# A change to a kernel

A Trainium2 kernel in Tile. Each change is traced through the code before it is run; then its result is given, and at the end why.

## The inputs

From the reference program:

~~~python
D_MODEL = 1024
BATCH = 1
SEQ = 1024
DEPTH = 1
DEC_BATCH = 1
DEC_SEQ = 32
PAST_LEN = 512
CHUNK = 64
C_CONV = D_MODEL // 2
CONV_WIDTH = 31
N_HEADS = 8
HEAD_DIM = 64
D_ATTN = N_HEADS * HEAD_DIM
D_FF = 4 * D_MODEL
Q_BLOCK = 128
LN_EPS = 1e-5
ATTN_SCALE = HEAD_DIM ** -0.5
NEG_INF = -1e30
DN_ALPHA = (2 * DEPTH) ** 0.25
DN_BETA = (8 * DEPTH) ** -0.25
OFF_GLU = 0
OFF_Q = OFF_GLU + 2 * C_CONV
OFF_K = OFF_Q + D_ATTN
OFF_V = OFF_K + D_ATTN
OFF_F = OFF_V + D_ATTN
OFF_G = OFF_F + N_HEADS
D_IN = OFF_G + 2 * D_MODEL
kernel_name = "conformer_conv_fox_gated_hybrid_step"
_drawn_inputs = setup_inputs
def setup_inputs(seed: int = 0) -> dict:
    key = jax.random.key(seed)
    ks = jax.random.split(key, 24)
    f32 = jnp.float32
    def nrm(k, shape, scale):
        return jax.random.normal(k, shape, f32) * scale
    return {
        "x_prompt": nrm(ks[0], (BATCH, SEQ, D_MODEL), 1.0),
        "x_sample": nrm(ks[1], (DEC_BATCH, DEC_SEQ, D_MODEL), 1.0),
        "cache_conv": nrm(ks[2], (DEPTH, DEC_BATCH, CONV_WIDTH - 1, C_CONV), 0.5),
        "cache_k": nrm(ks[3], (DEPTH, DEC_BATCH, PAST_LEN, N_HEADS, HEAD_DIM), 1.0),
        "cache_v": nrm(ks[4], (DEPTH, DEC_BATCH, PAST_LEN, N_HEADS, HEAD_DIM), 1.0),
        "cache_logf": jax.nn.log_sigmoid(3.0 + nrm(ks[5], (DEPTH, DEC_BATCH, PAST_LEN, N_HEADS), 1.0)),
        "w_in": nrm(ks[6], (DEPTH, D_MODEL, D_IN), D_MODEL ** -0.5),
        "b_f": 3.0 + nrm(ks[7], (DEPTH, N_HEADS), 0.5),
        "w_dw": nrm(ks[8], (DEPTH, CONV_WIDTH, C_CONV), CONV_WIDTH ** -0.5),
        "b_dw": nrm(ks[9], (DEPTH, C_CONV), 0.02),
        "ln_conv_g": 1.0 + nrm(ks[10], (DEPTH, C_CONV), 0.02),
        "ln_conv_b": nrm(ks[11], (DEPTH, C_CONV), 0.02),
        "w_conv_out": nrm(ks[12], (DEPTH, C_CONV, D_MODEL), C_CONV ** -0.5),
        "w_attn_out": nrm(ks[13], (DEPTH, D_ATTN, D_MODEL), D_ATTN ** -0.5),
        "w_o": nrm(ks[14], (DEPTH, D_MODEL, D_MODEL), DN_BETA * D_MODEL ** -0.5),
        "ln1_g": 1.0 + nrm(ks[15], (DEPTH, D_MODEL), 0.02),
        "ln1_b": nrm(ks[16], (DEPTH, D_MODEL), 0.02),
        "w_up": nrm(ks[17], (DEPTH, D_MODEL, D_FF), D_MODEL ** -0.5),
        "w_down": nrm(ks[18], (DEPTH, D_FF, D_MODEL), DN_BETA * D_FF ** -0.5),
        "ln2_g": 1.0 + nrm(ks[19], (DEPTH, D_MODEL), 0.02),
        "ln2_b": nrm(ks[20], (DEPTH, D_MODEL), 0.02),
    }
def setup_inputs(seed=0):
    import zlib
    import numpy as np
    out = dict(_drawn_inputs(seed))
    spreads = {}
    factors = {'cache_logf': 54.624,
     'b_dw': 8.0,
     'ln_conv_g': 23.718,
     'ln_conv_b': 24.564,
     'ln1_g': 2.745,
     'ln1_b': 2.741,
     'ln2_g': 8.194,
     'ln2_b': 8.374,
     'cache_k': 3.655}
    for name, (base, spread) in spreads.items():
        noise = np.random.default_rng([zlib.crc32(name.encode()), seed]).standard_normal(out[name].shape)
        drawn = base * np.exp(spread * noise) if base else spread * noise
        out[name] = __import__('jax').numpy.asarray(drawn.astype(out[name].dtype))
    for name, factor in factors.items():
        out[name] = (out[name] * factor).astype(out[name].dtype)
    return out
~~~

## The kernel

This version passes the check below. Parts that the changes do not touch are left out, as marked.

~~~python
from itertools import chain
from contextlib import ExitStack, contextmanager
import numpy as np
import concourse.bass as bass
from concourse import mybir
from concourse._compat import with_exitstack
F32 = mybir.dt.float32
F32R = mybir.dt.float32r
BF16 = mybir.dt.bfloat16
AF = mybir.ActivationFunctionType
ALU = mybir.AluOpType
AX = mybir.AxisListType
PSUM = bass.MemoryType.PSUM
P = 128
D = 1024
SEQ = 1024
DEC = 32
T = SEQ + DEC
NCH = 3
CH = T // NCH
# ... lines 21 to 26 left out
DH = 64
D_FF = 4096
EPS = 1e-5
ALPHA = 2.0 ** 0.25
BIG = 1e30
KD = D // P
# ... lines 33 to 35 left out
CC = NC // 3
NT = SEQ // P
FB = 4
NFB = D_FF // P // FB
RW = 1040
# ... lines 41 to 46 left out
LAG = 1000
# ... lines 48 to 62 left out
RDVE = ((0, 1), (2,))
TAIL = (352, 352, 352)
CB = T // 4
NB = 4
GROUPS = ((0, 2), (1,), (3,))
ORDER = (0, 2, 1, 3)
NPL = 3
PAIRS = (*range(4, 16), 3)
NKB = 6
# ... lines 72 to 78 left out
class Issue:
    def __init__(self, nc):
        self.nc = nc
        self.t = dict.fromkeys(("pe", "act", "dve", "pool", "dma"), 0.0)
        self.at, self.free, self.last = {}, {}, {}
        self.background = []
        self.filler, self.quota = [], 0.0
        self.always = lambda: None
# ... lines 87 to 104 left out
        e, by = self.at.get(self.key(ap), (0.0, eng))
# ... lines 106 to 126 left out
    def add(self, gen, group):
        s = [gen, ("pe", 0), group]
        self.background.append(s)
        return s
    def finish(self, last):
        for s in list(self.background):
            if last in self.background and s[2] == last[2]:
                while s[1] is not None:
                    s[1] = next(s[0], None)
# ... lines 136 to 140 left out
    def drain(self):
        while self.background:
            s = min(self.background, key=lambda s: max(self.due(s[1]), self.t["dve"] + SLACK))
            s[1] = next(s[0], None)
            if s[1] is None:
                self.background.remove(s)
    def pick(self, n, bias=0.0):
        pool, dve = (max(self.t[e], self.t["pe"] - 500) for e in ("pool", "dve"))
        return "pool" if pool + n * 1.97 + 150 + bias < dve + n * 1.01 + 80 else "dve"
    def step(self, force=False):
        while self.filler:
# ... lines 152 to 154 left out
            more = next(f[0], False)
            if more is False:
                self.filler.pop(0)
# ... lines 158 to 174 left out
    def dma(self, out, in_):
        self.run("dma", max(450, Issue.size(out) * out.shape[0] * 4 / 360), [out], [in_])
        out, in_ = (t.bitcast(F32) if t.dtype == F32R else t for t in (out, in_))
        self.nc.sync.dma_start(out, in_)
    def mm(self, ps, w, x, start, stop):
        n = self.size(ps)
        self.run("pe", 122 if n == CB else max(107, n / 2.36) if x.dtype != F32 else max(430, n * 1.71), [ps], [w, x])
        self.nc.tensor.matmul(ps, lhsT=w, rhs=x, start=start, stop=stop)
# ... lines 183 to 185 left out
    def act(self, out, in_, func, bias=None, **kw):
        aps = [] if bias is None else [bias]
        self.run("act", self.size(in_) * 0.81 + (62 if self.psum(in_) else 103) + 93 * len(aps),
                 [out] + [v for k, v in kw.items() if k == "accum_out"], [in_] + aps)
        if bias is not None:
            kw["bias"] = bias
        self.nc.scalar.activation(out, in_, func, **kw)
    def cp(self, out, in_):
        self.run("dve", self.size(in_) * (1.01 if self.psum(in_) else 0.51) + 80, [out], [in_])
        self.nc.vector.tensor_copy(out, in_)
    def tt(self, out, a, b, op, eng="dve"):
        n = self.size(out)
        self.run(eng, n * 1.01 + 80 if eng == "dve" else n * 1.97 + 150, [out], [a, b])
        (self.nc.vector if eng == "dve" else self.nc.gpsimd).tensor_tensor(out, a, b, op)
# ... lines 200 to 202 left out
    def stt(self, out, a, s, b, op0, op1):
        self.run("dve", self.size(out) * 1.01 + 140, [out], [a, b])
        self.nc.vector.scalar_tensor_tensor(out, a, s, b, op0, op1)
# ... lines 206 to 208 left out
class Slots:
    def __init__(self, issue, pool):
        self.issue, self.pool, self.used = issue, pool, {}
    def tile(self, shape, dtype, name, tag=None, bufs=1):
        if tag is None:
            return self.pool.tile(shape, dtype, name=name)
        t = self.pool.tile(shape, dtype, name=name, tag=tag, bufs=bufs)
        used = self.used.setdefault(tag, [])
        used.append(t.tensor.name)
        if len(used) > bufs:
            self.issue.free[used[-1]] = self.issue.last.get(used[-1 - bufs], 0.0) + 60
        return t
def col(t, k):
    return t[:, k * P:(k + 1) * P]
def f32(t):
    return t.bitcast(F32)
@with_exitstack
def hybrid_layer(ctx: ExitStack, tc, io):
    nc = tc.nc
    I = Issue(nc)
    dma, mm, act, cp, tt, ts, stt = I.dma, I.mm, I.act, I.cp, I.tt, I.ts, I.stt
    ADD, SUB, MUL, MAX, MIN = ALU.add, ALU.subtract, ALU.mult, ALU.max, ALU.min
    @contextmanager
    def pool(name, **kw):
        with tc.tile_pool(name=name, bufs=1, reuse_waits="tile", **kw) as p:
            yield Slots(I, p)
    ctx.enter_context(tc.manual_schedule(engines={mybir.EngineType.PE, mybir.EngineType.DVE, mybir.EngineType.Activation, mybir.EngineType.Pool}))
    const = ctx.enter_context(pool("const"))
    ring = ctx.enter_context(pool("ring"))
    chunks = [slice(c * CH, (c + 1) * CH) for c in range(NCH)]
    qk_s = {n: tc.dram_tile([H * DH, T], F32, name=f"{n}_s") for n in ("qh", "ql", "kh", "kl")}
# ... lines 240 to 242 left out
    g_s = tc.dram_tile([16, P, T], F32, name="g_s")
    s_s = [tc.dram_tile([NJ, P, T], F32, name=f"s{i}_s") for i in range(2)]
    x1_s = tc.dram_tile([KD, P, T], F32, name="x1_s")
    h_s = [[tc.dram_tile([P, 2, 2, 2, CB], F32, name=f"h{b}_{i}_s") for i in range(7)] for b in range(NKB)]
    hp_s = [tc.dram_tile([P, 2, T], F32, name=f"hp{i}_s") for i in range(4 * (NFB - NKB))]
    o_s = [tc.dram_tile([H * DH, T], F32, name=f"o{i}_s") for i in range(2)]
# ... lines 249 to 254 left out
    def par(name, j):
        return prm[:, PRM[name] + j:PRM[name] + j + 1]
    plan = [io["w_in"][m] for j in range(NJ) for m in (NJ + j, j)]
    plan += [io["w_v"][half, g] for half in range(2) for g in range(2)]
    plan += [io["w_in"][m + j] for j in range(4) for m in (8, 12)]
    plan += [io["w_in"][16 + m] for m in range(16)]
    plan += [io["w_y"][m] for m in range(KD)]
    NWO = len(plan)
    plan += [io["w_o"][m] for m in range(KD)]
    plan += [io["w_o"][m] for _ in range(2) for m in range(0, KD, 2)]
    plan += [io["w_up"][f] for f in range(2 * NPL)]
# ... lines 266 to 273 stand in the diff
            self.engine, self.limit = "dve", NWO + 1
        def load(self):
            i = len(self.raw)
            held["raw"] += 1
            self.raw.append(ring.tile([P, RW // 2], F32, tag="raw", bufs=RAWB, name=f"raw{i}"))
            w = plan[i // 2]
            n = w.shape[1] // 2
            dma(self.raw[i][:, :n], w[:, i % 2 * n:(i % 2 + 1) * n])
        def split(self):
            i = self.halves
# ... lines 284 to 290 stand in the diff
            n = plan[i // 2].shape[1] // 2
            hi, lo = (t[:, i % 2 * n:(i % 2 + 1) * n] for t in self.parts[-1])
            raw = self.raw[i][:, :n]
            act(hi, raw, AF.Copy)
            tt(lo, raw, f32(hi), SUB, self.engine)
            held["raw"] -= 1
        def ahead(self):
            while len(self.raw) < 2 * self.limit and held["raw"] < RAWB:
                self.load()
            while self.halves < len(self.raw) and I.ready(self.raw[self.halves]) <= I.t["pe"] and \
                    (self.halves % 2 or self.halves // 2 in kept or held["parts"] < RB):
                self.split()
                if len(self.raw) < 2 * self.limit:
                    self.load()
        def take(self):
            self.ahead()
            i = self.taken
            while self.halves < 2 * i + 2:
                if len(self.raw) == self.halves:
                    self.load()
                self.split()
            self.taken += 1
            return self.parts[i]
        def drop(self):
            if self.done not in kept:
                held["parts"] -= 1
            self.done += 1
    class Sums:
        def __init__(self, units):
            self.units, self.n, self.raw, self.sums, self.src, self.parts, self.pool = units, -5, {}, {}, {}, {}, None
        def load(self, u, i):
            if u < len(self.units):
                t = ring.tile([P, RW // 2], F32, tag="raw", bufs=RAWB, name=f"sraw{u}_{i}")[:, :512]
                dma(t, self.units[u][i])
                self.raw[u, i] = t
        def total(self, name, u, a, b, op):
            t = self.pool.tile([P, 512], F32, tag="sum", bufs=4, name=f"{name}_{u}")
            tt(t, a, b, op)
            self.sums[name, u] = t
        def step(self):
# ... lines 331 to 333 left out
            if u < len(self.units):
                raw = [self.raw.get((u, i)) for i in range(4)]
                if o == 2:
                    self.total("s1", u, raw[1], raw[3], ADD)
                    self.total("s2", u, self.sums["s1", u], raw[0], SUB)
                if o == 4:
                    self.total("s3", u, raw[0], raw[1], SUB)
                    self.load(u + 1, 0)
                    self.load(u + 1, 1)
                if o == 5:
                    self.total("s4", u, raw[2], self.sums["s2", u], SUB)
                    self.load(u + 1, 2)
                if (n + 5) % 2 == 0:
                    self.tiles = [ring.tile([P, RW], F32R, tag=x, bufs=RB, name=f"s{x}{n + 5}") for x in ("whi", "wlo")]
                m = (n + 5) % 2 * 512
                self.parts[n + 5] = [t[:, m:m + 512] for t in self.tiles]
                self.src[n + 5] = raw[0] if o == 0 else raw[2] if o == 1 else raw[3] if o == 6 else                     self.sums[(0, 0, "s2", "s1", "s3", "s4")[o], u]
                act(self.parts[n + 5][0], self.src[n + 5], AF.Copy)
            if n + 4 in self.parts:
                hi, lo = self.parts[n + 4]
                tt(lo, self.src[n + 4], f32(hi), SUB)
                if (n + 4) % 7 == 6:
                    self.load((n + 4) // 7 + 1, 3)
            return self.parts.pop(n, None)
    W = Weights()
    units = [[io["w_up"][2 * p + i][:, j * 512:j * 512 + 512] for j in range(2) for i in range(2)] for p in PAIRS]
    units += [[io["w_ds"][b, g, :, i, j, :] for j in range(2) for i in range(2)] for b in range(NKB) for g in range(2)]
    S = Sums(units)
    I.always = W.ahead
    def mm3(ps, terms, late=False, low=False):
        order = [(0, i, j) for i in range(len(terms)) for j in range(3)]
        if late:
# ... lines 366 to 369 left out
        for s, (_, i, j) in enumerate(order):
# ... lines 371 to 375 left out
    def dense(ps, terms, late=False):
        for _ in mm3(ps, terms, late):
            I.service()
    xp = ctx.enter_context(pool("x"))
    def row(i, name, dtype=F32R):
        return xp.tile([P, T], dtype, tag=f"x{i}", bufs=1, name=name)
    xh = [row(k, f"xh{k}") for k in range(KD)]
    xl = [row(KD + k, f"xl{k}") for k in range(KD)]
    def on_x(w, c, rows=None):
        return [(col(w[0], k), col(w[1], k), xh[k][:, chunks[c]], xl[k][:, chunks[c]]) for k in range(KD)]
    def gates(tiles, banks, staging, tag, bufs, xh_read=None):
        for m in tiles:
            w = W.take()
            split = xh_read is not None and m == tiles[-1]
            parts = {}
            for c in range(NCH):
                if c not in parts:
                    two = range(c, NCH) if split and c == NCH - 2 else (c,)
                    for b in two:
                        ps = banks(f"g{m}_{b}")[:, :CH]
                        parts[b] = ps, mm3(ps, on_x(w, b), low=len(two) > 1)
                    if len(two) > 1:
                        for b in two:
                            for _ in range(2):
                                next(parts[b][1])
                                yield None
                        xh_read()
                ps, steps = parts[c]
# ... lines 404 to 409 left out
                if c == NCH - 1:
                    W.drop()
                yield None
    with pool("conv") as pv_, pool("a") as pa, pool("pa", space=PSUM) as psa:
        num = [0]
        def bank(name):
            num[0] += 1
            return psa.tile([P, 512], F32, tag="acc", bufs=8, name=f"ps_{name}_{num[0]}")
# ... lines 418 to 450 left out
        ps = bank("warm")[:, :256]
        for _ in range(WARM):
# ... lines 453 to 501 left out
        def conv():
# ... lines 503 to 517 left out
            sums, rstds = [], []
# ... lines 519 to 541 left out
            late = None
            for piece in pieces + [None]:
# ... lines 544 to 550 left out
                if late:
                    c, j, z, s = late
                    stt(z, z, par("lcb", j), s, ADD, MUL)
                    hi, lo = (pv_.tile([P, CC], F32R, tag=x, bufs=4, name=f"{x}{c}_{j}") for x in ("csh", "csl"))
# ... lines 555 to 563 left out
                late = (*piece, y, sg) if piece else None
# ... lines 565 to 620 left out
        for half in range(2):
            ws = [W.take() for g in range(2)]
            for t in range(9):
# ... lines 624 to 639 left out
                hs = slice(4 * half, 4 * half + 4)
# ... lines 641 to 649 left out
        for m in range(4):
            for name in "qk":
                w = W.take()
                for c in range(NCH):
# ... lines 654 to 657 left out
                    hi = pa.tile([P, CH], F32R, tag="qkh", bufs=2, name=f"{name}h_{m}_{c}")
                    act(hi, a, AF.Copy)
                    lo = pa.tile([P, CH], F32R, tag="qkl", bufs=2, name=f"{name}l_{m}_{c}")
                    tt(lo, a, f32(hi), SUB)
                    rows = slice(m * P, (m + 1) * P)
# ... lines 663 to 667 left out
        for _ in gates(range(GA), bank, pa, "sig", 4):
# ... lines 669 to 680 left out
    W.engine = "pool"
    ctx_g = ExitStack()
    pg = ctx_g.enter_context(pool("g", side="right"))
    last_o = [pg.tile([P, T], F32R, name=f"yo{x}3") for x in "hl"]
# ... lines 685 to 689 left out
    with pool("b") as pb, pool("pb", space=PSUM) as psb:
# ... lines 691 to 706 left out
        new = slice(SEQ, T)
        def bbank(name):
            return psb.tile([P, 512], F32, tag="acc", bufs=2, name="ps_" + name)
# ... lines 710 to 750 left out
        def load_cached(g, i):
# ... lines 752 to 754 left out
            hs, hr = slice(2 * g, 2 * g + 2), slice(2 * g * DH, 2 * (g + 1) * DH)
            def heads(t):
                return t.rearrange("p (n x) -> p n x", n=2)
            def rows(name):
# ... lines 759 to 775 left out
            def parts():
# ... lines 777 to 792 left out
        loaded = {}
        def load(n):
            if n == len(units) - 1:
                load_gates(0, pg, 1)
            if n < len(units):
                kind, h = units[n]
# ... lines 799 to 810 left out
        def fold(pv, n, tag, outs, parts=1, into=None):
            at = 0 if into is None else into[0]
# ... lines 813 to 833 left out
        class Rows:
            def __init__(self, ops, h, r, pair):
                self.ops, self.h, self.r, self.pair, self.n = ops, h, r, pair, (r + 1) * P
# ... lines 837 to 853 left out
            def turn(self):
                b = self.r % 2
                self.rest = []
                for g in range(0, self.r + 1, 4):
# ... lines 858 to 867 left out
                    self.rest.append((tl, pt[:, 0:m, :], f32(th)))
            def values(self):
# ... lines 870 to 882 left out
                cols = slice(j * 256, (j + 1) * 256)
                if h < 6:
                    fold(pv, 256, f"{h}_{j}", [(slice(0, 256), (slice(h * DH, (h + 1) * DH), cols))])
                else:
                    fold(pv, 256, f"{h}_{j}", [], into=((h - 6) * DH, cols))
        class Stream:
            def __init__(self, ops, g):
                self.ops, self.g = ops, g
# ... lines 891 to 906 left out
            def turn(self):
# ... lines 908 to 910 left out
                self.rest = []
                for dst, k0, k1 in ((t[:, 0], 0, 4), (t[:, 1, 0:1], 4, 5)):
# ... lines 913 to 918 left out
                    hi, lo = dst[0:r, :, 0:2 * DEC], dst[0:r, :, 2 * DEC:]
                    act(hi, src, AF.Copy)
                    self.rest.append((lo, src, f32(hi)))
            def values(self):
# ... lines 923 to 931 left out
                fold(pv, 2 * DEC, f"s{g}", [(slice(n * DEC, (n + 1) * DEC),
                                             (slice((2 * g + n) * DH, (2 * g + n + 1) * DH), new)) for n in range(2)], 2)
        def work():
            load(0)
            for n, (kind, h) in enumerate(units):
                ops = loaded.pop(n)
                if kind == "cached":
# ... lines 939 to 941 left out
                for i, r in enumerate(ROWS):
# ... lines 943 to 949 left out
        I.quota = Q0
        for a0 in chain(work(), (None,) * 3):
# ... lines 952 to 964 left out
            if a2:
                for r in a2.rest:
                    tt(*r, SUB)
# ... lines 968 to 970 left out
        while I.step(True):
            pass
    ctx_s = ExitStack()
    pc = ctx.enter_context(pool("c"))
    cblocks = [slice(b * CB, (b + 1) * CB) for b in range(NB)]
    num = [0]
    bank_pool, ln_pool = [None], [None]
# ... lines 978 to 985 stand in the diff
        if m == 0:
            return None
        a = acc[m][:, cs]
        if m == 1:
            s = tmp("lnsum", 2, f"lnsum_{tag}")[:, :cs.stop - cs.start]
            tt(s, acc[0][:, cs], a, ADD, eng)
# ... lines 992 to 994 left out
    turned = []
# ... lines 996 to 1006 left out
    def mean(ps, parts):
        for i, a in enumerate(parts):
            mm(ps, mean_d, a, i == 0, i == len(parts) - 1)
    def norm_out(cs, tag, s, emit, need=()):
        turned.append(False)
        return norm_steps(cs, tag, s, emit, [s, *need], len(turned) - 1)
    def norm_steps(cs, tag, s, emit, need, nth):
        n = cs.stop - cs.start
        tiles = [a[:, cs] for a in acc]
        margin = 0.0 if tag >= MUS else NMARGIN
        yield (margin, need)
        yield lambda: nth < 2 or turned[nth - 2]
# ... lines 1019 to 1025 left out
        for m, t in enumerate(tiles):
            e = I.pick(n, SBIAS) if tag >= MUS else "dve"
            tt(t, t, mus if e == "pool" else mu, SUB, e)
            total = squares(sq, t, total, nth, n, tag)
            if m % 2:
                yield ("dve", "act", LAG)
# ... lines 1032 to 1035 left out
        act(rstd, var, AF.Sqrt, bias=eps)
        I.recip(rstd, rstd)
        for m in range(KD):
            emit(m, rstd, tiles)
            turned[nth] = m == KD - 1
            yield ("dve", "act", LAG)
    with pool("ps1", space=PSUM) as bank_pool[0]:
        yo = [cbank("yo", "mu", 2)[:, :CB]]
        with pool("y") as py:
            W.engine = "dve"
# ... lines 1046 to 1049 left out
            order = [(m, b) for m in range(KD) for b in range(NB)]
            first = order[YM * NB:]
            ahead, merged = [], []
            for m in (1, 2):
                load_gates(m, py, 2)
            def y_part(b, m, cs):
                w = yw[m]
# ... lines 1057 to 1065 stand in the diff
                while first and len(ahead) < (5 if n < YM * NB else 1):
                    fm, fb = first.pop(0)
                    if fm == len(yw):
                        yw.append(W.take())
                    ps = cbank("yc")[:, :CB]
                    dense(ps, y_part(0, fm, cblocks[fb]))
                    ahead.append(ps)
                ps = yo.pop() if yo else cbank("yo", "mu", 2)[:, :CB]
                dense(ps, y_part(1, m, cblocks[b]))
# ... lines 1075 to 1077 left out
                tt(prod[0], yc[m][:, cblocks[b]] if m < YM else ahead.pop(0), prod[0], MUL)
                tt(prod[1], ps, prod[1], MUL)
                tt(prod[0], prod[0], prod[1], ADD)
                if merged:
                    split(*merged.pop())
                merged.append((prod[0], m, b))
                if b == NB - 1:
                    W.drop()
            split(*merged.pop())
        ctx_g.close()
        acc = [row(m, f"acc{m}", F32) for m in range(KD)]
        xt = {}
        W.limit, W.engine = NPLAN, "dve"
        S.pool = ctx_s.enter_context(pool("s", side="right"))
        with pool("l1") as ln_pool[0]:
            LNW, LNQ = CB, 2
            xrs = []
            xorder = [(m, b) for g in GROUPS for m in range(KD) for b in g]
            def load_x(i):
                if i < len(xorder):
                    m, b = xorder[i]
                    xrs.append(tmp("xr", 3, f"xr2_{i}"))
                    dma(xrs[-1], io["x"][m, :, cblocks[b]])
# ... lines 1101 to 1113 stand in the diff
                        tt(tl[i][k // 2][:, k % 2 * 2 * CB:(k % 2 + 1) * 2 * CB], t, f32(hi), SUB)
                def put(i, k, t, m, cs):
                    if m not in th:
                        th[m] = row(m, f"th{m}")
# ... lines 1118 to 1140 stand in the diff
            x1_norm = {}
            taken = 0
            wk = {}
            for group in GROUPS:
                sums = {}
                for m in range(KD):
# ... lines 1147 to 1157 stand in the diff
                        W.drop()
# ... lines 1159 to 1175 stand in the diff
                    r, f, b = pending.pop(0)
                    act(r, r, AF.Square)
                    sp = ln_pool[0].tile([P, 2, CB], F32R, tag="spp", bufs=3, name=f"spp{f}_{b}")
                    act(sp[:, 0, :], r, AF.Copy)
                    halves.append((sp, r, f, b))
                    if len(halves) > 1:
                        second_half()
            halves = []
            def second_half():
# ... lines 1185 to 1192 stand in the diff
                I.finish(x1_norm[b])
                if n >= len(order) - NB:
                    for i in ((0, 1, 2, 3), (), (), ())[n - len(order)]:
                        S.load(0, i)
# ... lines 1197 to 1216 stand in the diff
            I.flush()
    def grid(ap):
        return ap.rearrange("p (s x) -> p s x", s=2)
    def pair_bank(name):
        num[0] += 1
        return psd.tile([P, 2, 512], F32, tag="pair", bufs=4, name=f"ps_{name}_{num[0]}")
    def product(name, terms):
        ps = pair_bank(name)
        for s, half in enumerate(terms):
            out = ps[:, s, :CB]
            for n, (wh, wl, h, l) in enumerate(half):
                mm(out, wh, h, n == 0, False)
                mm(out, wh, l, False, False)
                mm(out, wl, h, False, n == len(half) - 1)
        return ps[:, :, :CB]
    def x_op(i):
# ... lines 1233 to 1259 stand in the diff
                return ph.tile([P, 2, CB], F32, tag="r", bufs=8, name=name)
            def parts(r, dst, name, order):
                sp = []
                def first():
                    sp.append(ph.tile([P, 2, 2, CB], F32R, tag="sp", bufs=4, name=name))
                    act(sp[0].rearrange(order)[:, 0], r, AF.Copy)
                def second():
                    hi, lo = (sp[0].rearrange(order)[:, i] for i in range(2))
                    tt(lo, r, f32(hi), SUB)
                    dma(dst, sp[0] if order.startswith("p s") else sp[0].rearrange("p h s x -> p h (s x)"))
                return first, second
            def operands(name, rs, dst):
                r11, r12, r21, r22 = rs
                t3 = []
                def less(a, b):
                    return lambda: tt(a, a, b, SUB)
                def third():
                    t3.append(ph.tile([P, 2, CB], F32, tag="t3", bufs=1, name=f"t3_{name}"))
                    tt(t3[0], r22, r12, SUB)
                def of(i, r):
                    return parts(r, dst(i), f"sp{i}_{name}", "p s h x -> p h s x")
# ... lines 1281 to 1288 left out
                act(r, r, AF.Relu)
                act(r, r, AF.Square)
            steps = []
            def go(i):
                now = steps.pop(0) if steps else []
                for f in now:
                    f()
# ... lines 1296 to 1305 stand in the diff
                act(r21, go(0), AF.Copy)
                r11 = hidden(f"r11_{p}")
                tt(r11, r21, go(1), ADD)
                square(r11)
                tt(r21, r21, go(2), ADD)
                r12 = hidden(f"r12_{p}")
# ... lines 1312 to 1321 left out
                for f in late:
                    f()
                rs, kb, fp = [r11, r12, r21, r22], p // 2 - (NFB - NKB), p % 2
                if kb >= 0:
                    steps = operands(f"{p}", rs, lambda i, kb=kb, fp=fp: h_s[kb][i][:, :, fp])
                else:
                    last = [parts(rs[q], hp_s[2 * p + q // 2][:, :, q % 2 * 2 * CB:(q % 2 + 1) * 2 * CB], f"spp{q}_{p}",
                                  "p h s x -> p h s x") for q in (0, 3, 1, 2)]
                    for first, second in last:
# ... lines 1331 to 1367 stand in the diff
                tt(c21, c21, a6, ADD)
# ... lines 1369 to 1376 stand in the diff
                for g in range(2):
# ... lines 1378 to 1383 stand in the diff
                        u = loaded[7 * kb + i]
                        for n in range(2):
                            q = 2 * g + n
                            ps = product(f"d{i}", [[(col(wh, 2 * n + f), col(wl, 2 * n + f), u[s][:, 2 * f * CB:(2 * f + 1) * CB],
                                                     u[s][:, (2 * f + 1) * CB:(2 * f + 2) * CB]) for f in range(2)] for s in range(2)])
                            v = total(q, i).rearrange("p (s x) -> p s x", s=2)
                            if kb == 0:
# ... lines 1391 to 1406 stand in the diff
    ln_pool[0] = ctx.enter_context(pool("l2"))
    LNW, LNQ = max(TAIL), 3
    W.limit = len(plan)
# ... lines 1410 to 1420 stand in the diff
                ts(o, t, par("l2b", m), None, ADD)
            else:
                tt(t, t, rstd, MUL, e)
                act(o, t, AF.Identity, bias=par("l2b", m), scale=par("l2g", m))
# ... lines 1425 to 1435 stand in the diff
        return [(col(w[0], 2 * i + m % 2), col(w[1], 2 * i + m % 2), hs[4 * f + i][0][:, cs], hs[4 * f + i][1][:, cs])
                for f, w in enumerate(wd[2 * (m // 2):2 * (m // 2) + 2]) for i in range(FB)]
    def down_first(cs, tiles):
        ps = [cbank("dn")[:, :cs.stop - cs.start] for _ in range(tiles)]
        parts = [mm3(p, down_terms(m, cs)) for m, p in enumerate(ps)]
        for g in parts:
            next(g)
            next(g)
            I.service()
        for g in parts:
# ... lines 1446 to 1448 left out
    for i, cs in enumerate(tail):
        first = down_first(cs, 4) if i == 0 else []
        def more(m):
# ... lines 1452 to 1454 left out
            dense(ps, down_terms(m, cs))
# ... lines 1456 to 1459 left out
        for m in range(KD):
            ps = more(m)
            a = acc[m][:, cs]
            tt(a, ps, a, ADD)
            s = run_sum(cs, m, s, f"n2_{i}", I.pick(n, RBIAS))
        I.add(norm_out(cs, f"n2_{i}", s, output(cs), [acc[KD - 1][:, cs]]), f"n2_{i}")
    n, tag = cs.stop - cs.start, "n2_last"
    tiles = [a[:, cs] for a in acc]
    nth, sq, var, s, held_ps = len(turned), [], None, None, {}
    def spare(name):
        return tmp("xr", 3, name)[:, :n]
    def both(m):
        nonlocal var
        if m:
            tt(tiles[m], held_ps.pop(m), tiles[m], ADD)
        if 0 < m < KD - 1:
            tt(s, s, tiles[m], ADD, "pool" if m in SPOOL else "dve")
        var = squares(sq, tiles[m], var, nth, n, tag)
    for m in range(KD):
        held_ps[m] = more(m)
        if m == 0:
            tt(tiles[0], held_ps.pop(0), tiles[0], ADD)
            mu = cbank("mu_last", "mu", 2)[:, :n]
            part = spare("lnpart")
        if m == KM:
            mean(mu, [tiles[0]])
            act(part, mu, AF.Copy, scale=float(KD))
            for k in range(KD):
                tt(tiles[k], tiles[k], part, SUB, "dve" if k in PSUB else "pool")
            s = spare("lnsum2")
            cp(s, tiles[0])
            for k in range(KM):
                both(k)
        elif m > KM:
            both(m - 1)
# ... lines 1495 to 1497 left out
    both(KD - 1)
    tt(var, var, sq[-1], ADD)
    mm(md, mean_d, tiles[-1], False, True)
    ps = cbank("var_last", "var", 1)[:, :n]
    mean(ps, [var])
    rest, rest2 = spare("lnrest"), spare("lnrest2")
    act(rest, md, AF.Copy)
    act(rest2, md, AF.Square)
    for m in RSUB:
        tt(tiles[m], tiles[m], rest, SUB, "pool")
    early, late = RDVE
    for m in early:
        tt(tiles[m], tiles[m], md, SUB)
    tt(rest2, ps, rest2, SUB)
    rstd = tmp("lnrstd", 2, "rstd_last")[:, :n]
    act(rstd, rest2, AF.Sqrt, bias=eps)
    for m in late:
        tt(tiles[m], tiles[m], md, SUB)
    I.recip(rstd, rstd)
    emit = output(cs, True)
    for m in range(KD):
        emit(m, rstd, tiles)
_OUTS = [("y", (KD, P, T)), ("conv_p", (P, NJ, HIST)), ("conv_d", (P, NJ, HIST)), ("k", (H * DH, T)),
         ("v", (T, H * DH)), ("logf", (P, 9, H))]
def _laid_out(inputs):
# ... lines 1523 to 1527 left out
    def per(v):
        return v.reshape(-1, P).T
# ... lines 1530 to 1532 left out
    r["x"] = c(np.concatenate([a["x_prompt"][0], a["x_sample"][0]], 0).T.reshape(KD, P, T))
# ... lines 1534 to 1539 left out
    r["w_ds"] = c(a["w_down"][0].reshape(8, 2, 2, P, 2, 2, 2, P).transpose(0, 4, 3, 6, 2, 5, 1, 7)[NFB - NKB:].reshape(NKB, 2, P, 2, 2, 512))
    r["w_down"] = c(a["w_down"][0].reshape(8, FB, P, 4, 256).transpose(0, 3, 2, 1, 4).reshape(8, 4, P, 1024)[:NFB - NKB])
# ... lines 1542 to 1551 left out
    mask = np.where(i[None, :] > i[:, None], np.float32(BIG), np.float32(0))
    mask_s = np.where(i[None, :DEC] > (i % DEC)[:, None], np.float32(BIG), np.float32(0))
# ... lines 1554 to 1556 left out
def kernel(**inputs):
# ... lines 1558 to 1561 left out
    arrays, io = {}, {}
    for name, a in _laid_out(inputs).items():
        arrays[f"in_{name}_dram"] = a
        io[name] = nc.dram_tensor(f"in_{name}_dram", a.shape, F32, kind="ExternalInput").ap()
    for name, shape in _OUTS:
        io[name] = nc.dram_tensor(f"out_{name}_dram", shape, F32, kind="ExternalOutput").ap()
# ... lines 1568 to 1577 left out
    def rows(a, s):
# ... lines 1579 to 1583 left out
~~~

## The check

Each version is built for the chip and then run in the instruction-level simulator with its race detector on. The run must end, and the outputs must be finite and agree with the reference within bounds. A version can fail by a data race, a semaphore race, a deadlock, NaN or inf, wrong values, a read of memory that it has not written, or a refusal by the build. The simulator fills memory that was never written with NaN and refuses most reads of bytes that still belong to an earlier tile. Tile gives a tile its slot at its first write; tiles of one tag take their slots in the order in which the code first writes them, while other ready work may be reordered; a deadlock over slots is found when the kernel is built.

## Change 1, to the kernel above

~~~diff
--- before.py
+++ after.py
@@ -266,8 +266,7 @@
     NPLAN = len(plan)
     plan += [io["w_down"][fb, og] for og in range(4) for fb in range(NFB - NKB)]
     held = dict(raw=0, parts=0)
-    kept = {NWO + m: 7 + m for m in range(1, KD, 2)}
-    kept.update({NPLAN + i: 7 + i for i in range(1, 8, 2)})
+    kept = {NWO + m: lambda m=m: [row(7 + m + n, f"{x}_wo{m}") for n, x in enumerate(("whi", "wlo"))] for m in range(1, KD, 2)}
     class Weights:
         def __init__(self):
             self.raw, self.parts, self.taken, self.done, self.halves = [], [], 0, 0, 0
@@ -284,7 +283,7 @@
             self.halves += 1
             if i % 2 == 0:
                 if i // 2 in kept:
-                    self.parts.append([row(kept[i // 2] + n, f"{x}{i // 2}") for n, x in enumerate(("whi", "wlo"))])
+                    self.parts.append(kept[i // 2]())
                 else:
                     held["parts"] += 1
                     self.parts.append([ring.tile([P, RW], F32R, tag=x, bufs=RB, name=f"{x}{i // 2}") for x in ("whi", "wlo")])
@@ -978,8 +977,15 @@
     def cbank(name, tag="acc", bufs=5):
         num[0] += 1
         return bank_pool[0].tile([P, 512], F32, tag=tag, bufs=bufs, name=f"ps_{name}_{num[0]}")
-    def big(name):
-        return tuple(pc.tile([P, KD, CB], F32R, tag=x, bufs=NB, name=name + x[-1]) for x in ("xmh", "xml"))
+    def quad(b, part, half, name):
+        return pc.tile([P, 4, CB], F32R, tag=f"q{b}{part}{half}", bufs=1, name=f"{name}{part}{half}")
+    class Big:
+        def __init__(self, name, b):
+            self.parts = [[quad(b, part, half, name) for half in range(2)] for part in "hl"]
+        def at(self, part, k):
+            return self.parts[part][k // 4][:, k % 4, :]
+        def both(self, k):
+            return self.at(0, k), self.at(1, k)
     def tmp(tag, bufs, name):
         return ln_pool[0].tile([P, LNW], F32, tag=tag, bufs=bufs, name=name)
     def run_sum(cs, m, s, tag, eng="dve"):
@@ -1057,9 +1063,10 @@
                 return [(col(w[0], 4 * b + k), col(w[1], 4 * b + k), h[:, cs], l[:, cs])
                         for k, (h, l) in enumerate(zip(yr["so"[b] + "h"], yr["so"[b] + "l"]))]
             def split(y, m, b):
-                cp(mt[b][0][:, m, :], y)
-                tt(mt[b][1][:, m, :], y, f32(mt[b][0][:, m, :]), SUB)
-            mt = {b: big(f"m{b}") for b in ORDER}
+                hi, lo = mt[b].both(m)
+                cp(hi, y)
+                tt(lo, y, f32(hi), SUB)
+            mt = {b: Big(f"m{b}", b) for b in ORDER}
             for n, (m, b) in enumerate(order):
                 if b == 0 and 0 < m < KD - 2:
                     load_gates(m + 2, py, 2)
@@ -1101,13 +1108,11 @@
             tl, th = {}, {}
             step_b = const.tile([P, 4], F32, name="step_b")
             tt(step_b, prm[:, PRM["l1b"] + 4:PRM["l1b"] + 8], prm[:, PRM["l1b"]:PRM["l1b"] + 4], SUB)
-            finished = [0]
             def combine():
                 for n, i in enumerate((2, 1, 3, 4)):
                     tl[i] = [row(8 + 2 * n + k, f"tl{i}_{k}") for k in range(2)]
-                yield lambda: len(turned) == NB and turned[-1]
                 t1, t2 = slice(0, 2 * CB), slice(2 * CB, T)
-                lag, late = ("dve", "act", LAG), []
+                late = []
                 def second():
                     while late:
                         i, k, t, hi = late.pop(0)
@@ -1118,23 +1123,23 @@
                     act(th[m][:, cs], t, AF.Copy)
                     late.append((i, k, t, th[m][:, cs]))
                 for k in range(4):
-                    yield lambda k=k: finished[0] >= 8 * min(k + 1, 2)
                     a, b, bias = acc[k], acc[4 + k], par("l1b", 4 + k)
-                    d3, d2 = (ln_pool[0].tile([P, T], F32, tag="d", bufs=4, name=f"d{i}_{k}") for i in (3, 2))
+                    d3, d2 = (ln_pool[0].tile([P, T], F32, tag="d0", bufs=2, name=f"d{i}_{k}") for i in (3, 2))
                     (d3, d1), (d2, d4) = ((d[:, t1], d[:, t2]) for d in (d3, d2))
                     stt(d3, b[:, t2], step_b[:, k:k + 1], a[:, t2], ADD, SUB)
                     tt(d1, a[:, t2], a[:, t1], SUB)
+                    yield
                     second()
-                    yield lag
                     put(3, k, d3, k, t1)
                     put(1, k, d1, k, t2)
+                    yield
                     stt(d2, b[:, t2], bias, d1, ADD, SUB)
                     stt(d4, b[:, t1], bias, d2, ADD, SUB)
-                    yield lag
+                    yield
                     second()
-                    yield lag
                     put(2, k, d2, 4 + k, t2)
                     put(4, k, d4, 4 + k, t1)
+                    yield
                 second()
             load_x(0)
             load_x(1)
@@ -1147,11 +1152,10 @@
                     again = m in wk
                     w = wk[m] if again else W.take()
                     for b in group:
-                        mh, ml = mt[b]
                         load_x(taken + 2)
                         taken += 1
                         ps = cbank("o")[:, :CB]
-                        dense(ps, [(col(w[0], k), col(w[1], k), mh[:, k, :], ml[:, k, :]) for k in range(KD)])
+                        dense(ps, [(col(w[0], k), col(w[1], k), *mt[b].both(k)) for k in range(KD)])
                         stt(acc[m][:, cblocks[b]], xrs.pop(0), ALPHA, ps, MUL, ADD)
                         sums[b] = run_sum(cblocks[b], m, sums.get(b), f"n1_{b}")
                     if not again:
@@ -1159,17 +1163,17 @@
                     if m % 2:
                         wk[m] = w
                 for b in group:
-                    xc = big(f"x1_{b}")
+                    xc = Big(f"x1_{b}", b)
                     xt[b] = xc
                     def emit(m, rstd, tiles, xc=xc, b=b):
                         stt(tiles[m], tiles[m], par("l1g", m), rstd, MUL, MUL)
                         for m in range(max(m - 1, 0), m if m < KD - 1 else KD):
                             t = tiles[m]
-                            act(xc[0][:, m, :], t, AF.Identity, bias=par("l1b", m))
+                            hi, lo = xc.both(m)
+                            act(hi, t, AF.Identity, bias=par("l1b", m))
                             dma(x1_s[m, :, cblocks[b]], t)
-                            stt(xc[1][:, m, :], t, par("l1b", m), f32(xc[0][:, m, :]), ADD, SUB)
+                            stt(lo, t, par("l1b", m), f32(hi), ADD, SUB)
                     x1_norm[b] = (I.add(norm_out(cblocks[b], f"n1_{b}", sums[b], emit), f"n1_{b}"))
-            I.add(combine(), "combine")
             ws, pending, held_r = [], [], []
             def rest():
                 if pending:
@@ -1185,8 +1189,8 @@
                 sp, r, f, b = halves.pop(0)
                 tt(sp[:, 1, :], r, f32(sp[:, 0, :]), SUB)
                 dma(hp_s[f][:, :, cblocks[b]], sp)
-                finished[0] += 1
             order = [(f, b) for b in ORDER for f in range(4)] + [(f, b) for f in range(4, 2 * NPL) for b in ORDER]
+            sums = combine()
             for n, (f, b) in enumerate(order):
                 if len(ws) == f:
                     ws.append(W.take())
@@ -1197,20 +1201,24 @@
                     for _ in range((0, 1, 2, 2)[n - len(order)]):
                         S.step()
                 ps = cbank("up")[:, :CB]
-                dense(ps, [(col(ws[f][0], k), col(ws[f][1], k), xt[b][0][:, k, :], xt[b][1][:, k, :]) for k in range(KD)])
+                dense(ps, [(col(ws[f][0], k), col(ws[f][1], k), *xt[b].both(k)) for k in range(KD)])
                 if n < 16:
                     if n % 4 == 0:
-                        held_r.append(ln_pool[0].tile([P, T], F32, tag="d", bufs=4, name=f"r{n}"))
+                        held_r.append(ln_pool[0].tile([P, T], F32, tag=f"d{n // 8}", bufs=2, name=f"r{n}"))
                     r = held_r[-1][:, n % 4 * CB:(n % 4 + 1) * CB]
                 else:
                     r = tmp("rp", 3, f"r{f}_{b}")
                 act(r, ps, AF.Relu)
                 pending.append((r, f, b))
-                if len(turned) == NB and turned[-1]:
-                    for _ in range(3):
-                        rest()
+                if n >= 12:
+                    for _ in range(2):
+                        next(sums, None)
+                for _ in range(0 if n < 8 else 1 if 12 <= n < 16 or n > 18 else 2):
+                    rest()
                 if b == ORDER[-1]:
                     W.drop()
+            for _ in sums:
+                pass
             while pending:
                 rest()
             second_half()
@@ -1233,27 +1241,32 @@
         def get(s, k):
             t1, t2 = cblocks[s], cblocks[2 + s]
             if i in (0, 1, 5):
-                xc = xt[s if i < 2 else 2 + s]
-                k += 0 if i == 0 else 4
-                return xc[0][:, k, :], xc[1][:, k, :]
+                return xt[s if i < 2 else 2 + s].both(k if i == 0 else k + 4)
             n = {2: 2, 3: 1, 4: 3, 6: 4}[i]
             return {1: th[k][:, t2], 2: th[4 + k][:, t2], 3: th[k][:, t1], 4: th[4 + k][:, t1]}[n], tl[n][k // 2][:, (k % 2 * 2 + s) * CB:(k % 2 * 2 + s + 1) * CB]
         return get
-    made, loaded, hs = [10], {}, []
-    def unit(name, rows=True):
-        i = made[0] % 12
-        made[0] += 1
-        if i >= 4 or not rows:
-            t = pc.tile([P, 2, T], F32R, tag=("xmh", "xml")[i % 2], bufs=NB, name=name)
-            return [t[:, 0, :], t[:, 1, :]]
-        return [row(8 + 2 * i + n, f"{name}_{n}") for n in range(2)]
+    loaded, hs = {}, []
+    places = [("quad", 2 + n, 0) for n in range(2)] + [("quad", n, half) for half in range(2) for n in range(2)]
+    places += [("quad", 2 + n, 1) for n in range(2)] + [("row",)] + [("own", n) for n in range(3)]
+    def unit(name, i):
+        kind, *at = places[i]
+        if kind == "quad":
+            return [quad(at[0], x, at[1], f"{name}_").rearrange("p k t -> p (k t)") for x in "hl"]
+        if kind == "row":
+            return [row(14 + n, f"{name}_{n}") for n in range(2)]
+        where = pw if at[0] < 2 else pd
+        return [where.tile([P, T], F32R, tag=f"own{at[0]}{n}", bufs=1, name=f"{name}_{n}") for n in range(2)]
     def load_h():
         n = len(loaded)
         if n < 7 * NKB:
-            u = unit(f"hu{n}")
+            u = unit(f"hu{n}", n % 12)
             for s in range(2):
                 dma(u[s], h_s[n // 7][n % 7][:, s].rearrange("p f h x -> p (f h x)"))
             loaded[n] = u
+    def load_hs(f, i):
+        hs.append(unit(f"hs{f}", i))
+        for n in range(2):
+            dma(hs[f][n], hp_s[f][:, n, :])
     with pool("ps2", space=PSUM) as psd:
         with pool("h") as ph:
             def hidden(name):
@@ -1296,10 +1309,10 @@
                 wh, wl = S.step()
                 x = x_op(i)
                 ps = product(f"u{i}", [[(col(wh, k), col(wl, k), *x(s, k)) for k in range(4)] for s in range(2)])
-                if p == PAIRS[-1]:
-                    for _ in range((0, 2, 1, 1, 1, 0, 2)[i]):
-                        load_h()
+                if (p, i) in ahead:
+                    load_h()
                 return ps
+            ahead = [(PAIRS[-2], 0), (PAIRS[-2], 3)] + [(PAIRS[-1], i) for i in (1, 2, 4, 6)]
             for p in PAIRS:
                 late = [] if len(steps) < 8 else steps.pop()
                 r21 = hidden(f"r21_{p}")
@@ -1331,37 +1344,37 @@
                         first()
                     for first, second in last:
                         second()
+        pw = ctx.enter_context(pool("w"))
         with pool("d") as pd:
             acc = [row(m, f"acc2_{m}", F32) for m in range(KD)]
-            aux = [pd.tile([P, 3, 2 * CB], F32, name=f"aux{q}") for q in range(4)]
+            aux = [row(8 + n, f"aux{n}", F32)[:, h * 2 * CB:(h + 1) * 2 * CB] for n in range(6) for h in range(2)]
+            w1 = [pw.tile([P, RW], F32R, name=f"w{x}1") for x in "hl"]
             half1, half2 = slice(0, 2 * CB), slice(2 * CB, T)
             def total(q, i):
                 if i in (0, 2, 3):
-                    return aux[q][:, (0, None, 1, 2)[i], :]
+                    return aux[3 * q + (0, None, 1, 2)[i]]
                 return {1: acc[2 * q][:, half1], 5: acc[2 * q][:, half2], 6: acc[2 * q + 1][:, half1],
                         4: acc[2 * q + 1][:, half2]}[i]
-            def x1_row(m, cs):
-                t = pd.tile([P, T], F32, tag="x1r", bufs=2, name=f"x1r{m}_{cs.start}")[:, :cs.stop - cs.start]
+            def x1_half(m, cs):
+                t = pd.tile([P, 2 * CB], F32, tag="x1r", bufs=2, name=f"x1r{m}_{cs.start}")
                 dma(t, x1_s[m, :, cs])
                 return t
             def residual():
                 for m in range(KD):
-                    cs = half1 if m % 2 else slice(0, T)
-                    t = x1_row(m, cs)
-                    yield
-                    yield
-                    act(t, t, AF.Identity, bias=par("l1b", m))
-                    yield
-                    stt(acc[m][:, cs], t, ALPHA, acc[m][:, cs], MUL, ADD)
-                    yield
+                    for cs in (half1,) if m % 2 else (half1, half2):
+                        t = x1_half(m, cs)
+                        yield
+                        yield
+                        act(t, t, AF.Identity, bias=par("l1b", m))
+                        yield
+                        stt(acc[m][:, cs], t, ALPHA, acc[m][:, cs], MUL, ADD)
+                        yield
             def combined(q):
                 c11, c12, c21, c22 = total(q, 1), total(q, 5), total(q, 6), total(q, 4)
                 a1, a6, a5 = (total(q, i) for i in (0, 2, 3))
-                x = x1_row(2 * q + 1, half2)
                 tt(c11, c11, a1, ADD)
                 tt(a6, a6, a1, ADD)
                 yield
-                act(x, x, AF.Identity, bias=par("l1b", 2 * q + 1))
                 tt(a5, a5, a6, ADD)
                 tt(a6, a6, c22, ADD)
                 yield
@@ -1369,8 +1382,13 @@
                 tt(c22, c22, a5, ADD)
                 yield
                 tt(c12, c12, a5, ADD)
+                x = x1s.pop(q)
+                act(x, x, AF.Identity, bias=par("l1b", 2 * q + 1))
                 stt(c22, x, ALPHA, c22, MUL, ADD)
-            extra = iter(())
+            kept[NPLAN + 1] = lambda: w1
+            for n in range(3):
+                kept[NPLAN + 3 + 2 * n] = lambda n=n: unit(f"wk{n}", 3 + n)
+            extra, wd = iter(()), []
             for kb in range(NKB):
                 if kb == 1:
                     extra = residual()
@@ -1378,6 +1396,7 @@
                     end = kb == NKB - 1 and g == 1
                     if end:
                         extra = chain(combined(0), combined(1))
+                        x1s = {q: x1_half(2 * q + 1, half2) for q in range(2)}
                     for i in range(7):
                         wh, wl = S.step()
                         next(extra, None)
@@ -1391,16 +1410,21 @@
                                 act(v, ps, AF.Copy)
                             else:
                                 tt(v, ps, v, ADD)
-                        if g == 1 or kb == 0 and i < 5:
+                        if g == 1 or kb == 0 and i == 0:
                             load_h()
+                        if kb == NKB - 1 and g == 0 and 0 < i < 6:
+                            load_hs(i - 1, 5 + i)
                         if end:
-                            W.limit = NPLAN + (0, 1, 1, 3, 4, 6, 8)[i]
+                            if 0 < i < 4:
+                                load_hs(4 + i, i - 1)
+                            W.limit = NPLAN + (1, 1, 2, 3, 3, 4, 5)[i]
                             W.ahead()
-                            for f in (range(6), (6,), (7,), (), (), (), ())[i]:
-                                hs.append(unit(f"hs{f}", False))
-                                for n in range(2):
-                                    dma(hs[f][n], hp_s[f][:, n, :])
-            for _ in chain(extra, combined(2), combined(3)):
+            for _ in range(2):
+                wd.append(W.take())
+            for _ in extra:
+                pass
+            x1s.update({q: x1_half(2 * q + 1, half2) for q in (2, 3)})
+            for _ in chain(combined(2), combined(3)):
                 pass
     ctx_s.close()
     bank_pool[0] = ctx.enter_context(pool("ps3", space=PSUM))
@@ -1410,11 +1434,10 @@
     def output(cs, new=False):
         n = cs.stop - cs.start
         if new:
-            out = [f32(pc.tile([P, 2 * T], F32R, tag=x, bufs=NB, name=f"out{x}"))[:, :4 * n].rearrange("p (k t) -> p k t", k=4)
-                   for x in ("xmh", "xml")]
+            out = [row(8 + k, f"out{k}", F32)[:, :2 * n].rearrange("p (k t) -> p k t", k=2) for k in range(4)]
         def emit(m, rstd, tiles):
             t = tiles[m]
-            o = out[m // 4][:, m % 4, :] if new else t
+            o = out[m // 2][:, m % 2, :] if new else t
             e = I.pick(n, BIAS)
             if e == "dve" and I.t["act"] > I.t["dve"]:
                 stt(t, t, par("l2g", m), rstd, MUL, MUL)
@@ -1425,11 +1448,10 @@
             if not new:
                 dma(io["y"][m, :, cs], o)
             elif m % 2:
-                dma(io["y"][m - 1:m + 1, :, cs].rearrange("k p t -> p k t"), out[m // 4][:, m % 4 - 1:m % 4 + 1, :])
+                dma(io["y"][m - 1:m + 1, :, cs].rearrange("k p t -> p k t"), out[m // 2])
         return emit
     ends = [sum(TAIL[:i]) for i in range(len(TAIL) + 1)]
     tail = [slice(a, b) for a, b in zip(ends, ends[1:])]
-    wd = []
     def down_terms(m, cs):
         while len(wd) <= 2 * (m // 2) + 1:
             wd.append(W.take())
~~~

### Trace

1. The diff in order.
- `kept` becomes a map of callables. The w_o entries still make `row(7 + m + n)`, tags x8 to x15. The NPLAN entries move later.
- `big` (tags xmh/xml, bufs=NB) becomes `Big` over `quad`, tags `q{b}{part}{half}`, bufs=1, shape [P, 4, CB].
- `split`, `dense` and `emit` address `mt`/`xt` through `both`.
- `combine` leaves the background list and is stepped by hand. Its tiles use tag "d0", bufs=2; `held_r` uses d0/d1.
- `unit` takes a place index: quads, rows x14/x15, or "own" tiles in `pw`/`pd`. `load_hs` is new and the load times change.
- `aux` moves from four `pd` tiles to rows x8 to x13.
- The residual is read in halves; `x1s` is new.
- w_down uses w1 and places 3 to 5, with new limits; `output` uses rows x8 to x11.

2. Space of the quads. Before: 8 tiles of 8·264·4 = 8448 B, which is 67584 B. After: 16 tags of 4·264·4 = 4224 B, also 67584 B. No growth.

3. Can `x1_b` take the slots of `m_b`? Both use the tags `q{b}..`. `x1_b` is first written by `emit` in the norm of block b, which is added after `for m in range(KD)` has issued every `dense` reading `mt[b]` for that group. All readers of m_b therefore precede it in program order, and `emit` waits for them. Within `emit`, `hi` is written before `f32(hi)` is read. Closed.

4. The removed waits of `combine`: `turned[-1]` and `finished`. At n = 12, b = ORDER[3] = 3, and `I.finish(x1_norm[b])` runs block 3's generator to its end before `next(sums, None)`; blocks 0, 2 and 1 were finished at n = 0, 4 and 8. So acc is complete in program order.
   - Slots of d0: r0 (units 0 to 3) and r4 (units 4 to 7). `rest` runs twice at each of n = 8 to 11, covering units 0 to 7, with the second half of unit 7 left for n = 12.
   - At n = 12 the first `next` writes d3 and d1, both in one tile, into r0's slot. The tile holding d2/d4 is first written by the third `next`, at n = 13, after unit 7's second half. No cycle.
   - `put(3, k, ...)` writes `th[k]` over `acc[k]`, tag x{k}. The last reads of `acc[k]` are in the first step. `th[4 + k]` comes after the three `stt` that read `acc[4 + k]`. Closed.

5. Early `load_h` calls, n = 0 to 5, on places (2,h0), (3,h0), (0,h0), (1,h0), (0,h1), (1,h1). `x_op` reads blocks 0, 1 half 0 at i = 0, half 1 at i = 1, and blocks 2, 3 half 1 at i = 5. Blocks 2, 3 half 0 are not read there, so n = 0, 1 at PAIRS[-2] are safe. In the last pair n = 2, 3 come at i = 1, 2, and n = 4, 5 at i = 4, 6, all after the last reads. `pw` and `pd` are not touched by places up to 5.

6. Later loads. Unit 6 is loaded at kb = 0, g = 0, i = 0, before its use at i = 6. At g = 1, trip i loads n = 7(kb+1)+i over n − 12 = 7kb+i−5, already read: at kb = 0, i = 5, n = 12 takes place 0 from unit 0.
   - For kb = 5 the units 35 to 41 sit in places 11, 0, 1, 2, 3, 4, 5. `load_hs` takes places 6 to 10 during g = 0, free since kb = 4, and places 0, 1, 2 at end i = 1, 2, 3, after units 36, 37, 38 were read.
   - w_down entry 3 goes to place 3, which needs limit 4, so i = 5; unit 39 was read at i = 4. Entries 5 and 7 come after the loop. The places do not collide.

7. `aux`, the move to rows:
   `aux = [row(8 + n, f"aux{n}", F32)[:, h * 2 * CB:(h + 1) * 2 * CB] for n in range(6) for h in range(2)]`.
   How many tiles does this make? The element expression runs for every (n, h), so `row` is called twelve times, not six. `row` is `xp.tile([P, T], dtype, tag=f"x{i}", bufs=1, name=name)`, and `Slots.tile` calls `self.pool.tile` each time with no cache. Tag x8 therefore gets tile A (sliced 0:528, `aux[0]`) and a distinct tile B (sliced 528:1056, `aux[1]`), with one slot between them; likewise x9 to x13.

8. Which of these are live together? `total(q, i)` returns `aux[3 * q + (0, None, 1, 2)[i]]`. For q = 0, i = 0 is `aux[0]` (A of x8), i = 2 is `aux[1]` (B of x8), and i = 3 is `aux[2]`, the h = 0 tile of x9. For q = 1, i = 0 is `aux[3]`, the h = 1 tile of x9.
   - At kb = 0, g = 0, i = 0, `act(v, ps, AF.Copy)` writes A, which takes x8's slot once tl[2] is released.
   - At i = 2 the same line writes B, which needs x8's only slot. A is still needed: `tt(v, ps, v, ADD)` on A follows at kb = 1 to 5, and `combined(0)` reads a1.
   - Tag x9 is in the same state: `aux[3]` at i = 0 holds the slot and `aux[2]` is first written at i = 3.

9. Could A be released before B is written? B's write is on ScalarE at kb = 0, i = 2. A's later accesses are the DVE adds from kb = 1 on. Those need products whose weights come from `S.step`, with `act(self.parts[n + 5][0], ...)` on ScalarE behind the blocked copy. ScalarE is held in the written order by `tc.manual_schedule`, and the Trainium skill describes its queue as strict FIFO, so nothing later passes. B waits for A's release, A's release waits for adds at kb = 1 and later, and those wait for ScalarE behind B. Even with ScalarE free, `combined(0)` reads both `aux[0]` and `aux[1]`, so A's last read needs B's data. The cycle closes on every schedule.

10. Remaining places. Output rows: 2·352 = 704 columns fit 1056, and x8 to x11 follow the last aux reads. `x1r` uses bufs=2, and each pair in `x1s` is exactly two tiles. `x1s` is assigned in the `end` branch before the lazy `combined` pops from it.

11. Weighing. Data order, quads, places and `combine` hold as traced. The doubled `row` call leaves two simultaneously live tiles on a one-slot tag, six times over, with the first blocked write in the first down-projection trip. This is certain, and a slot cycle is found when the kernel is built. The forecast is a deadlock.

Verdict before the run: it deadlocks (chance of passing: 4 in 100).

### Result

The version deadlocked.

~~~text
DeadlockException: Deadlock detected!
Tile hu12_h0_14477 (needed by I-14479, InstDMACopy from kernel.py::178) is waiting for a slot of tag 'q2h0' of pool 'c' (bufs=1); all of that tag's slots are held by hu0_h0_13460.
Tile hu12_l0_14478 (needed by I-14480, InstDMACopy from kernel.py::178) is waiting for a slot of tag 'q2l0' of pool 'c' (bufs=1); all of that tag's slots are held by hu0_l0_13461.
Tile hu13_h0_14517 (needed by I-14519, InstDMACopy from kernel.py::178) is waiting for a slot of tag 'q3h0' of pool 'c' (bufs=1); all of that tag's slots are held by hu1_h0_13571.
Tile hu13_l0_14518 (needed by I-14520, InstDMACopy from kernel.py::178) is waiting for a slot of tag 'q3l0' of pool 'c' (bufs=1); all of that tag's slots are held by hu1_l0_13572.
Tile aux0_14010 (needed by I-14112, InstActivation from kernel.py::192) is waiting for a slot of tag 'x8' of pool 'x' (bufs=1); all of that tag's slots are held by aux0_14009.
Tile sraw15_0_14225 (needed by I-14226, InstDMACopy from kernel.py::178) is waiting for a slot of tag 'raw' of pool 'ring' (bufs=4); all of that tag's slots are held by sraw14_0_13938, sraw14_1_13940, sraw14_2_14025, sraw14_3_14097.
Tile ps_d4_220_14165 (needed by I-14166, InstMatmult from kernel.py::182) is waiting for a slot of tag 'pair' of pool 'ps2' (bufs=4); all of that tag's slots are held by ps_d2_216_14099, ps_d2_217_14113, ps_d3_218_14129, ps_d3_219_14143.
Tile hu14_h0_14797 (needed by I-14799, InstDMACopy from kernel.py::178) is waiting for a slot of tag 'q0h0' of pool 'c' (bufs=1); all of that tag's slots are held by hu2_h0_13767.
Tile hu14_l0_14798 (needed by I-14800, InstDMACopy from kernel.py::178) is waiting for a slot of tag 'q0l0' of pool 'c' (bufs=1); all of that tag's slots are held by hu2_l0_13768.
Tile x1r1_0_14805 (needed by I-14806, InstDMACopy from kernel.py::178) is waiting for a slot of tag 'x1r' of pool 'd' (bufs=2); all of that tag's slots are held by x1r0_0_14529, x1r0_528_14663.
[cut]
~~~

## Trying a fix

Steps 7 to 9 found it: holder `aux0_14009` is `aux[0]`, waiter `aux0_14010` is `aux[1]`, both on `x8` with bufs=1. The waits on `q2h0`, `raw`, `pair` and `x1r` follow; the message is cut. One `row` per index, sliced twice, is needed.

~~~diff
--- before.py
+++ after.py
@@ -1348,5 +1348,6 @@
         with pool("d") as pd:
             acc = [row(m, f"acc2_{m}", F32) for m in range(KD)]
-            aux = [row(8 + n, f"aux{n}", F32)[:, h * 2 * CB:(h + 1) * 2 * CB] for n in range(6) for h in range(2)]
+            aux_rows = [row(8 + n, f"aux{n}", F32) for n in range(6)]
+            aux = [t[:, h * 2 * CB:(h + 1) * 2 * CB] for t in aux_rows for h in range(2)]
             w1 = [pw.tile([P, RW], F32R, name=f"w{x}1") for x in "hl"]
             half1, half2 = slice(0, 2 * CB), slice(2 * CB, T)
~~~

Six tiles now sit on x8 to x13, one for each slot, and their twelve halves are the same disjoint ranges as intended, so no `aux` tile waits for another. No space is added. The remaining risk is what the deadlock hid: the early w_down tiles on the `ring` tags, whose `RB` is not printed. The printed orders of places and `x1r` tiles close, so a pass is likely. Chance of passing: 87 in 100.

The patched version passed the check.

The run confirms that the doubled allocation was the fault and that the other waits went with it; the patched version was not run on a chip. The patch cures the fault for the check. It keeps six rows in place of the `pd` tiles and gives up no part of the change. No other printed allocation shows the slip.

## Why change 1 failed

The rule that decides the case is Tile's: a tile holds its slot until all its accessors are done, and a second tile of a `bufs=1` tag waits for that, even if the two are sliced to disjoint columns. `Slots.tile` makes a new tile at each call, so two column ranges can be live in one slot at once only when they are slices of one tile.

Before the change each `q` had one `pd` tile with three slices, so no two `aux` tiles shared a slot.

On a chip. The build stops while the instructions are being ordered, so no program exists and nothing reaches a chip.

The trace in hindsight. Steps 7 to 9 decided it and hold. The message names the tag, the holder and the blocked ScalarE write that they predict.

The patched version passes with every other hunk unchanged, so the quads, the hand-stepped `combine`, the places and the limits hold together under this check, though none was tested alone. The waits of hu12 and hu13 were not a second fault. That the cycle closes even with ScalarE free was not run on its own; it rests on the printed reads in `combined`. Step 5 relied on calls of `go` for i = 4 and 6 that are not printed.

To carry over. When tiles are moved into a comprehension that slices them, count how often the allocating call runs: one call per slice on a `bufs=1` tag makes several tiles that must take one slot in turn, and the build deadlocks where they have to be live together.
